# A change to a kernel

A Trainium2 kernel in Tile for eight cores. Each change is traced through the code before it is run; then its result is given, and at the end why.

## The inputs

From the reference program:

~~~python
D_MODEL = 1024
BATCH = 1
SEQ = 1024
DEPTH = 1
HEAD_DIM = 64
FOX_HEADS = 8
DIL_GROUPS = ((128, 1), (512, 4), (2048, 16))
DIL_HEADS_PER_GROUP = 4
DIL_HEADS = DIL_HEADS_PER_GROUP * len(DIL_GROUPS)
D_FF = 4 * D_MODEL
ROPE_THETA = 500000.0
ROPE_DIM = HEAD_DIM // 4
Q_BLOCK = 128
EPS = 1e-6
NEG_INF = -1e30
FOX_W = FOX_HEADS * HEAD_DIM
DIL_W = DIL_HEADS * HEAD_DIM
DIL_OUT_W = DIL_HEADS_PER_GROUP * HEAD_DIM
IN_SPLIT_SIZES = (FOX_W, FOX_W, FOX_W, FOX_HEADS, DIL_W, DIL_W, DIL_W, D_MODEL, D_MODEL)
D_IN = sum(IN_SPLIT_SIZES)
kernel_name = 'hybrid_fox_dilated_gated_block'
_drawn_inputs = setup_float32
def setup_float32(seed: int = 0) -> dict:
    key = jax.random.key(0)
    ks = jax.random.split(key, 12)
    f32 = jnp.float32
    def nrm(k, shape, fan_in):
        return jax.random.normal(k, shape, f32) * (fan_in ** -0.5)
    return {
        'x': jax.random.normal(ks[0], (BATCH, SEQ, D_MODEL), f32),
        'norm_attn_g': 1.0 + 0.02 * jax.random.normal(ks[1], (DEPTH, D_MODEL), f32),
        'w_in': nrm(ks[2], (DEPTH, D_MODEL, D_IN), D_MODEL),
        'b_forget': 2.0 + 0.5 * jax.random.normal(ks[3], (DEPTH, FOX_HEADS), f32),
        'w_branch_a': nrm(ks[4], (DEPTH, FOX_W, D_MODEL), FOX_W),
        'w_branch_b': nrm(ks[5], (DEPTH, DIL_OUT_W, D_MODEL), DIL_OUT_W),
        'w_out': nrm(ks[6], (DEPTH, D_MODEL, D_MODEL), D_MODEL),
        'norm_mlp_g': 1.0 + 0.02 * jax.random.normal(ks[7], (DEPTH, D_MODEL), f32),
        'w_up': nrm(ks[8], (DEPTH, D_MODEL, D_FF), D_MODEL),
        'w_down': nrm(ks[9], (DEPTH, D_FF, D_MODEL), D_FF),
        'norm_final_g': 1.0 + 0.02 * jax.random.normal(ks[10], (D_MODEL,), f32),
    }
def setup_float32(seed=0):
    import zlib
    import numpy as np
    out = dict(_drawn_inputs(seed))
    spreads = {}
    factors = {'norm_attn_g': 6.822, 'norm_mlp_g': 8.932, 'norm_final_g': 8.483}
    for name, (base, spread) in spreads.items():
        noise = np.random.default_rng([zlib.crc32(name.encode()), seed]).standard_normal(out[name].shape)
        drawn = base * np.exp(spread * noise) if base else spread * noise
        out[name] = __import__('jax').numpy.asarray(drawn.astype(out[name].dtype))
    for name, factor in factors.items():
        out[name] = (out[name] * factor).astype(out[name].dtype)
    return out
def setup_inputs():
    return {k: jnp.asarray(v).astype(jnp.bfloat16) for k, v in setup_float32(0).items()}
~~~

## The kernel

This version passes the check below.

~~~python
import numpy as np
import concourse.bass as bass
from concourse import mybir
F32 = mybir.dt.float32
BF16 = mybir.dt.bfloat16
F16 = mybir.dt.float16
ACT = mybir.ActivationFunctionType
ALU = mybir.AluOpType
AX = mybir.AxisListType
NEG = -1.0e30
EPS = 1e-6
NW = 15
GROUPS = [list(range(8))]
def input_shard_spec():
    return {"x": (None, ("core_a", "core_b", "hbm"), None)}
def _np_bf16():
    import ml_dtypes
    return ml_dtypes.bfloat16
def _tables():
    i = np.arange(128)
    tau = np.where(i < 64, 2 * i, 2 * (i - 64) + 1)
    m = np.arange(128)
    out = {}
    out["ident"] = np.eye(128)
    ok = tau[None, :] <= tau[:, None]
    out["fS"] = np.where(ok, 0, NEG)
    out["fT"] = np.where(ok.T, 0, NEG)
    d = m[:, None] - m[None, :]
    g2 = [np.where((d % 8 == 0) & (d + 128 * j >= 0), 0, NEG) for j in (3, 2, 1, 0)]
    g1 = [np.where((d % 2 == 0) & (d + 128 * j >= 0) & (d + 128 * j <= 256), 0, NEG) for j in (0, 1, 2)]
    MS, MT = [], []
    for p in range(2):
        g0 = {}
        for e in (-1, 0, 1):
            diff = (2 * m + p)[:, None] - (128 * e + tau)[None, :]
            g0[e] = np.where((diff >= 0) & (diff <= 128), 0, NEG)
        blocks = g2 + [g0[0], g0[1], g1[0], g1[1], g0[-1], g1[2]]
        MS.append(np.concatenate(blocks, 1))
        MT.append(np.concatenate([b.T for b in blocks], 1))
    out["MS"] = np.stack(MS)
    out["MT"] = np.stack(MT)
    inv = np.power(np.float32(500000.0), -np.arange(8, dtype=np.float32) * 2.0 / 16)
    def cs(t):
        a = (t.astype(np.float32)[..., None] * inv).astype(np.float32)
        c, s_ = np.cos(a), np.sin(a)
        return np.concatenate([c, c, s_, s_], -1).astype(np.float32)
    ropeA = cs(128 * np.arange(8)[None, :] + tau[:, None]).reshape(128, 256)
    ropeB = np.stack([cs(2 * (128 * np.arange(4)[None, :] + m[:, None]) + p).reshape(128, 128) for p in range(2)])
    tri = (tau[:, None] <= tau[None, :]).astype(np.float32)
    return out, np.concatenate([tri, np.ones((128, 128), np.float32), ropeA], 1), ropeB
def kernel(tc, ins, outs):
    nc = tc.nc
    x = ins["x"]
    w_in = ins["w_in"][0].rearrange("(k p) c -> p k c", p=128)
    wa_d = ins["w_branch_a"][0].rearrange("(k p) c -> p k c", p=128)
    wb_d = ins["w_branch_b"][0].rearrange("(k p) c -> p k c", p=128)
    wo_d = ins["w_out"][0].rearrange("(k p) c -> p k c", p=128)
    wu_d = ins["w_up"][0].rearrange("(k p) c -> p k c", p=128)
    wd_d = ins["w_down"][0].rearrange("(k p) c -> p k c", p=128)
    out = outs[0]
    bf = _np_bf16()
    tabs, tri_np, ropeB_np = _tables()
    inl = {k: nc.inline_tensor(np.ascontiguousarray(v.astype(bf)), name="tb_" + k) for k, v in tabs.items()}
    inl_tri = nc.inline_tensor(np.ascontiguousarray(tri_np.astype(np.float32)), name="tb_tri")
    inl_rb = nc.inline_tensor(np.ascontiguousarray(ropeB_np), name="tb_ropeb")
    from contextlib import ExitStack
    st = ExitStack()
    with st:
        cst = st.enter_context(tc.sbuf_pool(name="cst", bufs=1))
        wk = st.enter_context(tc.sbuf_pool(name="wk", bufs=1))
        w8 = st.enter_context(tc.sbuf_pool(name="w8", bufs=NW))
        ps = st.enter_context(tc.psum_pool(name="ps", bufs=2))
        BUFS = {"s": 3, "t": 2, "v": 1, "m": 1, "g": 1}
        def P(tag, name, shape=(128, 512), dt=F32):
            return ps.tile(list(shape), dt, name=name, tag=tag, bufs=BUFS[tag])
        def slot(name, shape, dt=BF16):
            return w8.tile(list(shape), dt, name=name, tag="w")
        ld = nc.sync.dma_start
        st.enter_context(tc.manual_schedule())
        chain = []
        def after(ins, name):
            tc.add_manual_dep(ins.ins, name, mybir.DependencyInfo(mybir.DependencyClass.Sync, mybir.DependencyReason.DATA),
                              reason="pace")
        def bulk(out_, in_, gate=None):
            n = out_.shape[1] // 2
            for h in range(2):
                d = ld(out=out_[:, h * n:(h + 1) * n, :], in_=in_[:, h * n:(h + 1) * n, :])
                if len(chain) >= 2:
                    after(d, chain[-2].ins.name)
                if gate is not None:
                    after(d, gate.ins.name)
                chain.append(d)
        nc.scalar.preload_act_table_set("natural_log_exp_and_others")
        wz = wk.tile([128, 512], BF16, name="wz")
        nc.vector.memset(wz[:], 0.0)
        def warm(n):
            for i in range(n):
                pz = P("t", "pz")
                nc.tensor.matmul(pz[:], wz[:, 0:128], wz[:], start=True, stop=True)
        warm(10)
        xo = cst.tile([128, 1024], BF16, name="xo")
        xv = x[0].rearrange("(i w) d -> w i d", w=2)
        ld(out=xo[0:64, :], in_=xv[0])
        nc.scalar.dma_start(out=xo[64:128, :], in_=xv[1])
        ident = cst.tile([128, 128], BF16, name="ident")
        ld(out=ident[:], in_=inl["ident"][:, :])
        g1v = cst.tile([128, 8], BF16, name="g1v")
        nc.gpsimd.dma_start(out=g1v[:], in_=ins["norm_attn_g"][0].rearrange("(k p) -> p k", p=128))
        pid = nc.sync.partition_id()
        par = pid % 2
        hj = pid // 2
        f64 = pid * 64
        j64 = hj * 64
        QB, KB, VB = 1544, 2312, 3080
        GA = 3848
        WA = slot("WA", [128, 8, 336])
        WB = slot("WB", [128, 8, 448])
        def lw(t, c, off, n=64):
            ld(out=t[:, :, c:c + n], in_=w_in[:, :, bass.ds(off, n)], allow_slow_non_contiguous=True)
        lw(WA, 0, j64 + VB)
        lw(WA, 64, f64 + 1024)
        lw(WA, 128, j64 + KB)
        lw(WA, 192, pid + 1536, 1)
        bfor = cst.tile([128, 1], BF16, name="bfor")
        ld(out=bfor[:], in_=ins["b_forget"][0:1, bass.ds(pid, 1)].to_broadcast([128, 1]))
        hTa = slot("hTa", [128, 4096], F16)
        hTb = slot("hTb", [128, 4096], F16)
        hown = slot("hown", [128, 8, 512], F16)
        HC = [t[:, i * 2048:(i + 1) * 2048].rearrange("p (r f) -> p r f", r=8) for t in (hTa, hTb) for i in range(2)]
        def hk(k, r0, r1):
            return HC[k // 2][:, r0:r1, (k % 2) * 128:(k % 2 + 1) * 128]
        idh = cst.tile([128, 128], F16, name="idh")
        nhalf = cst.tile([128, 1], F32, name="nhalf")
        epsv = cst.tile([128, 1], F32, name="epsv")
        nc.vector.memset(nhalf[:], -0.5)
        nc.vector.memset(epsv[:], EPS)
        QK = cst.tile([128, 5632], F16, name="QK")
        qf, kf, k0 = QK[:, 0:1024], QK[:, 1024:2048], QK[:, 2048:3072]
        k1, k2 = QK[:, 3072:3584], QK[:, 3584:4096]
        qD = QK[:, 4096:5632].rearrange("p (g c) -> p g c", g=3)
        aA = cst.tile([128, 8, 216], F16, name="aA")
        aB = cst.tile([128, 4, 450], F16, name="aB")
        F4 = cst.tile([128, 8, 4], F16, name="F4")
        xrA = wk.tile([128, 8, 65], F32, name="xrA")
        xrB = wk.tile([128, 4, 5, 16], F32, name="xrB")
        zf = wk.tile([128, 8], F32, name="zf")
        one8 = wk.tile([128, 8], F32, name="one8")
        G = nc.gpsimd
        def memsets():
            G.memset(aA[:].rearrange("p r (a c) -> p r a c", a=3)[:, :, 0:2, 64:65], 1.0)
            G.memset(aB[:, :, 384:385], 1.0)
            G.memset(aB[:, :, 449:450], 1.0)
            G.memset(F4[:, :, 0:1], 64.0)
            G.memset(one8[:], 1.0)
        wd = []
        def load_wd(i, gate=None):
            n_, c = i // 4, i % 4
            t = slot("wd%d" % i, [128, 8, 512])
            bulk(t[:], wd_d[:, c * 8:(c + 1) * 8, n_ * 512:(n_ + 1) * 512], gate)
            wd.append(t)
        sq = wk.tile([128, 2], F32, name="sq")
        rs1 = wk.tile([128, 1], F32, name="rs1")
        junk = wk.tile([128, 1024], BF16, name="junk", tag="junk", bufs=2)
        jk0 = wk.tile([128, 1024], BF16, name="jk0", tag="junk", bufs=2)
        nc.scalar.activation(junk[:, 0:512], xo[:, 0:512], ACT.Square, accum_out=sq[:, 0:1])
        nc.vector.tensor_tensor_reduce(jk0[:, 0:512], xo[:, 512:1024], xo[:, 512:1024], 1.0, 0.0, ALU.mult, ALU.add, accum_out=sq[:, 1:2])
        nc.vector.tensor_scalar(sq[:, 1:2], sq[:, 1:2], 1.0 / 1024, EPS, ALU.mult, ALU.add)
        nc.scalar.activation(rs1[:], sq[:, 0:1], ACT.Ln, bias=sq[:, 1:2], scale=1.0 / 1024)
        nc.scalar.activation(rs1[:], rs1[:], ACT.Exp, scale=-0.5)
        g1f = cst.tile([128, 8], F32, name="g1f")
        nc.vector.tensor_copy(g1f[:], g1v[:])
        dg = wk.tile([128, 128], F16, name="dg")
        nc.vector.tensor_scalar(dg[:], ident[:], rs1[:], None, ALU.mult)
        hs_ = wk.tile([128, 8, 128], F16, name="hsend")
        px = [P("s", "px", (128, 4, 128)) for _ in range(2)]
        for k in (0, 1, 4, 5, 2, 3, 6, 7):
            nc.tensor.matmul(px[k // 4][:, k % 4, :], xo[:, k * 128:(k + 1) * 128], dg[:], start=True, stop=True)
        warm(6)
        for c in (0, 1):
            sent = nc.vector.tensor_tensor(hs_[:, 2 * c:2 * c + 2, :], px[0][:, 2 * c:2 * c + 2, :],
                                    g1f[:, 2 * c:2 * c + 2].unsqueeze(2).to_broadcast([128, 2, 128]), ALU.mult)
        for k in range(4, 8):
            nc.scalar.activation(hs_[:, k, :], px[1][:, k % 4, :], ACT.Copy, scale=g1f[:, k:k + 1])
        nc.vector.tensor_copy(idh[:], ident[:])
        nc.vector.memset(QK[64:128, :], 0.0)
        nc.vector.memset(QK[64:68, 0:1024], 64.0)
        nc.vector.memset(QK[64:65, 0:1024], 0.0)
        nc.vector.memset(QK[64:65, 2048:4096], 64.0)
        for c_, o_ in ((208, f64), (272, f64 + 512)):
            d = ld(out=WA[:, :, c_:c_ + 64], in_=w_in[:, :, bass.ds(o_, 64)], allow_slow_non_contiguous=True)
            after(d, sent.ins.name)
        wgb = slot("wgb", [128, 4096])
        wg = wgb[:, 0:2048].rearrange("p (k c) -> p k c", c=256)
        wb = wgb[:, 2048:4096].rearrange("p (k c) -> p k c", c=1024)
        def load_wg(gate):
            for i in range(2):
                d = ld(out=wg[:, :, i * 128:(i + 1) * 128], in_=w_in[:, :, bass.ds(pid * 128 + (GA + i * 1024), 128)])
                after(d, gate.ins.name)
        pAs = [P(t, "pA", (128, 2, 193)) for t in ("s", "t", "v", "m")]
        pqs = [P(t, "pq", (128, 4, 128)) for t in ("t", "g")]
        def evacA(j, part):
            cp = nc.scalar.copy if j % 2 == 0 else nc.vector.tensor_copy
            R = slice(2 * j, 2 * j + 2)
            if part == 0:
                cp(xrA[:, R, :], pAs[j][:, :, 128:193])
            else:
                cp(aA[:, R, :].rearrange("p r (a c) -> p r a c", a=3)[:, :, :, 0:64], pAs[j][:, :, 0:192].rearrange("p r (a c) -> p r a c", a=3))
        def chunkA(c):
            first = None
            for R in range(8):
                for k in (2 * c, 2 * c + 1):
                    i_ = nc.tensor.matmul(pAs[R // 2][:, R % 2, :], hk(k, R, R + 1)[:, 0, :], WA[:, k, 0:193],
                                          start=(k == 0 and R % 2 == 0), stop=(k == 7 and R % 2 == 1))
                    first = first or i_
                if c == 3 and R % 2 == 1:
                    evacA(R // 2, 0)
                    if R < 7:
                        evacA(R // 2, 1)
            return first
        def chunkQ(c):
            for h in range(2):
                for k in (2 * c, 2 * c + 1):
                    nc.tensor.matmul(pqs[h][:], WA[:, k, 208:336], hk(k, 4 * h, 4 * h + 4), start=(k == 0), stop=(k == 7))
        def evacQK(h):
            q_ = pqs[h][:].rearrange("p r t -> p (r t)")
            nc.scalar.mul(qf[0:64, h * 512:(h + 1) * 512], q_[0:64, :], 0.125)
            nc.vector.tensor_copy(kf[0:64, h * 512:(h + 1) * 512], q_[64:128, :])
        pv = nc.gpsimd.partition_id() % 2
        with tc.collective(replica_groups=GROUPS, shared_outs=[hTa[:], hTb[:]], sems=4) as cc:
            sems = cc.sems
            for c in range(4):
                cc.remote_dma_broadcast_einops(HC[c], hs_[:, 2 * c:2 * c + 2, :].rearrange("p k t -> p (k t)"), remote_sem=sems[c],
                                               repeat="R p f -> S p R f")
            memsets()
            for c in range(4):
                cc.wait_inc(sems[c], 16, acquire=[HC[c]])
                G.tensor_copy(hown[:, 2 * c:2 * c + 2, :].rearrange("p k (r i) -> p r k i", i=64),
                              HC[c].rearrange("p r (k t) -> p r k t", k=2)[:, :, :, bass.ds(pv * 64, 64)])
                f_ = chunkA(c)
                if c == 0:
                    load_wg(f_)
                if c >= 1:
                    chunkQ(c - 1)
            chunkQ(3)
        for i, o_ in enumerate((QB, QB + 256, QB + 512, KB + 256, KB + 512, VB + 256, VB + 512)):
            ld(out=WB[:, :, i * 64:(i + 1) * 64], in_=w_in[:, :, bass.ds(j64 + o_, 64)], allow_slow_non_contiguous=True)
        rB = cst.tile([128, 4, 32], F32, name="rB")
        ld(out=rB[:].rearrange("p a b -> p (a b)"), in_=inl_rb[bass.ds(par, 1), :, :].rearrange("o p c -> (o p) c"))
        tri = cst.tile([128, 512], F32, name="tri")
        ld(out=tri[:], in_=inl_tri[:, :])
        def rope(xr, cos, sin, o1, o2, shp, nm, lo, hi):
            A_ = wk.tile(shp, F32, name="rpA" + nm)
            B_ = wk.tile(shp, F32, name="rpB" + nm)
            G.tensor_tensor(A_[:], xr, cos, ALU.mult)
            G.tensor_tensor(B_[:], xr, sin, ALU.mult)
            G.tensor_tensor(o1, lo(A_), hi(B_), ALU.subtract)
            G.tensor_tensor(o2, hi(A_), lo(B_), ALU.add)
        def projB(b):
            pB = [None]
            def part(k0_, k1_):
                if k0_ == 0:
                    pB[0] = P("s", "pB")
                for k in range(k0_, k1_):
                    nc.tensor.matmul(pB[0][:, 0:448], hown[:, k, b * 128:(b + 1) * 128], WB[:, k, :], start=(k == 0), stop=(k == 7))
                if k1_ == 8:
                    nc.scalar.copy(aB[:, b, 0:384], pB[0][:, 0:384])
                    nc.scalar.copy(aB[:, b, 385:449], pB[0][:, 384:448])
                    nc.scalar.copy(xrB[:, b], pB[0][:, 0:320].rearrange("p (h d) -> p h d", d=64)[:, :, 0:16])
                    qk = aB[:, b, 0:320].rearrange("p (h d) -> p h d", d=64)
                    rope(xrB[:, b], rB[:, b, 0:16].unsqueeze(1).to_broadcast([128, 5, 16]),
                         rB[:, b, 16:32].unsqueeze(1).to_broadcast([128, 5, 16]),
                         qk[:, :, 0:8], qk[:, :, 8:16], [128, 5, 16], "b", lambda t: t[:, :, 0:8], lambda t: t[:, :, 8:16])
            return [lambda: part(0, 4), lambda: part(4, 8)]
        fillB = [projB(b) for b in range(4)]
        fS = cst.tile([128, 128], BF16, name="fS")
        fT = cst.tile([128, 128], BF16, name="fT")
        ld(out=fS[:], in_=inl["fS"][:, :])
        ld(out=fT[:], in_=inl["fT"][:, :])
        MS = cst.tile([128, 1280], BF16, name="MS")
        MT = cst.tile([128, 1280], BF16, name="MT")
        ld(out=MS[:], in_=inl["MS"][bass.ds(par, 1), :, :].rearrange("o p c -> (o p) c"))
        ld(out=MT[:], in_=inl["MT"][bass.ds(par, 1), :, :].rearrange("o p c -> (o p) c"))
        wa = slot("wa", [128, 4, 1024])
        bulk(wa[:], wa_d)
        bulk(wb, wb_d)
        wo = []
        for n_ in range(2):
            t = slot("wo%d" % n_, [128, 8, 512])
            bulk(t[:], wo_d[:, :, n_ * 512:(n_ + 1) * 512])
            wo.append(t)
        g2v = cst.tile([128, 8], BF16, name="g2v")
        ld(out=g2v[:], in_=ins["norm_mlp_g"][0].rearrange("(k p) -> p k", p=128))
        gfv = cst.tile([128, 1024], BF16, name="gfv")
        ld(out=gfv[:], in_=ins["norm_final_g"][:].unsqueeze(0).to_broadcast([128, 1024]))
        wu = []
        def load_wu(c, gate=None):
            t = slot("wu%d" % c, [128, 8, 512])
            bulk(t[:], wu_d[:, :, c * 512:(c + 1) * 512], gate)
            wu.append(t)
        for c in range(4):
            load_wu(c)
        load_wu(4)
        load_wu(5)
        az = wk.tile([128, 8], F32, name="az")
        nc.vector.tensor_scalar(zf[:].unsqueeze(2), xrA[:, :, 64:65], bfor[:], None, ALU.add)
        nc.vector.tensor_scalar(az[:], zf[:], -1.0, None, ALU.mult)
        nc.vector.tensor_tensor(az[:], az[:], zf[:], ALU.min)
        nc.scalar.activation(az[:], az[:], ACT.Exp)
        nc.scalar.activation(az[:], az[:], ACT.Ln, bias=1.0)
        lf = wk.tile([128, 8], F32, name="lf")
        nc.vector.scalar_tensor_tensor(lf[:], zf[:], 0.0, az[:], ALU.min, ALU.subtract)
        cs = wk.tile([128, 8], F32, name="cs")
        nc.vector.tensor_tensor_scan(cs[:], one8[:], lf[:], 0.0, ALU.mult, ALU.add)
        nc.vector.tensor_tensor(cs[:], cs[:], lf[:], ALU.subtract)
        evacA(3, 1)
        for h in range(2):
            evacQK(h)
        nc.scalar.preload_act_table_set("exp_and_others")
        rA = tri[:, 256:512].rearrange("p (r c) -> p r c", c=32)
        rope(xrA[:, :, 0:16], rA[:, :, 0:16], rA[:, :, 16:32], aA[:, :, 144:152], aA[:, :, 152:160], [128, 8, 16], "a",
             lambda t: t[:, :, 0:8], lambda t: t[:, :, 8:16])
        pF = P("m", "pF")
        nc.tensor.matmul(pF[:, 0:8], tri[:, 0:128], lf[:], start=True, stop=False)
        nc.tensor.matmul(pF[:, 0:8], tri[:, 128:256], cs[:], start=False, stop=True)
        nF = wk.tile([128, 8], F32, name="nF")
        nc.vector.tensor_scalar(nF[:], pF[:, 0:8], -1.0 / 64, None, ALU.mult)
        for i in range(3):
            nc.vector.tensor_copy(F4[:, :, 1 + i], nF[:])
            if i < 2:
                nc.vector.tensor_tensor(nF[:], nF[:], F4[:, :, 1 + i], ALU.subtract)
        gS = cst.tile([128, 8, 256], F16, name="gS")
        def gates(a, h):
            pg = [None]
            def part(k0_, k1_):
                if k0_ == 0:
                    pg[0] = P("s" if a == 0 else "g", "pg")
                for k in range(k0_, k1_):
                    nc.tensor.matmul(pg[0][:].rearrange("p (s t) -> p s t", s=4), wg[:, k, a * 128:(a + 1) * 128], hk(k, 4 * h, 4 * h + 4), start=(k == 0), stop=(k == 7))
                if k1_ == 8:
                    nc.scalar.activation(gS[:, h * 4:h * 4 + 4, a * 128:(a + 1) * 128], pg[0][:].rearrange("p (s t) -> p s t", s=4), ACT.Tanh, scale=0.5)
            return [lambda: part(0, 4), lambda: part(4, 8)]
        fill = []
        for a in range(2):
            for h in range(2):
                fill += gates(a, h)
            if a == 0:
                for f in fillB:
                    fill += f
        def run_fill(n):
            for _ in range(min(n, len(fill))):
                fill.pop(0)()
        run_fill(2)
        for h in range(2):
            pr = P("t", "pr")
            for b in range(4):
                nc.tensor.matmul(pr[64:68, b * 128:(b + 1) * 128], F4[:, h * 4 + b, :], idh[:], start=True, stop=True)
            (nc.scalar.copy if h else nc.vector.tensor_copy)(kf[64:68, h * 512:(h + 1) * 512], pr[64:68, :])
        run_fill(1)
        def trK0():
            pt0 = P("v", "pt0", (128, 1024), F16)
            for R in range(8):
                nc.tensor.transpose(pt0[0:64, R * 128:(R + 1) * 128], aA[:, R, 144:208], idh[:])
            nc.scalar.copy(k0[0:64, :], pt0[0:64, :])
        def trB1():
            pt1 = P("v", "pt1", (128, 1024), F16)
            pt3 = P("m", "pt3", (128, 1024), F16)
            for b in range(4):
                nc.tensor.transpose(pt1[:, b * 128:(b + 1) * 128], aB[:, b, 0:128], idh[:])
                nc.tensor.transpose(pt3[:, b * 128:(b + 1) * 128], aB[:, b, 128:256], idh[:])
            nc.scalar.mul(qD[0:64, 0, :], pt1[0:64, 0:512], 0.125)
            nc.scalar.mul(qD[0:64, 1, :], pt1[64:128, 0:512], 0.125)
            nc.vector.tensor_scalar(qD[0:64, 2, :], pt3[0:64, 0:512], 0.125, None, ALU.mult)
            nc.vector.tensor_copy(k1[0:64, :], pt3[64:128, 0:512])
        def trB2():
            pt2 = P("v", "pt2", (128, 1024), F16)
            for b in range(4):
                nc.tensor.transpose(pt2[0:64, b * 128:(b + 1) * 128], aB[:, b, 256:320], idh[:])
            nc.vector.tensor_copy(k2[0:64, :], pt2[0:64, 0:512])
        po_cur = {}
        oF = cst.tile([64, 1024], BF16, name="oF")
        oD = cst.tile([64, 512], BF16, name="oD")
        def put_mrow(mx, q_ap, ncol):
            negm = wk.tile([128, 1], F16, name="negm", tag="negm", bufs=4)
            if ncol == 1:
                nc.vector.tensor_scalar(negm[:], mx[:, 0:1], -1.0 / 64, None, ALU.mult)
            elif ncol == 2:
                nc.vector.tensor_scalar(negm[:], mx[:, 0:1], mx[:, 1:2], -1.0 / 64, ALU.max, ALU.mult)
            else:
                nc.vector.tensor_scalar(mx[:, 0:1], mx[:, 0:1], mx[:, 1:2], None, ALU.max)
                nc.vector.tensor_scalar(negm[:], mx[:, 0:1], mx[:, 2:3], -1.0 / 64, ALU.max, ALU.mult)
            return negm
        class Fox:
            def __init__(self, b):
                self.b = b
            def s(self):
                b = self.b
                n = 128 * (b + 1)
                mx = wk.tile([128, 4], F32, name="mx", tag="mx", bufs=4)
                nb_ = 0
                for c0 in range(0, n, 512):
                    w_ = min(512, n - c0)
                    t = P("s", "sf")
                    last = c0 + w_ == n
                    nc.tensor.matmul(t[:, 0:w_], qf[:, b * 128:(b + 1) * 128], kf[:, c0:c0 + w_], start=True, stop=not last)
                    if last:
                        nc.tensor.matmul(t[:, w_ - 128:w_], ident[:], fS[:], start=False, stop=True)
                    nc.vector.reduce_max(mx[:, nb_:nb_ + 1], t[:, 0:w_], axis=AX.X)
                    nb_ += 1
                self.negm = put_mrow(mx, None, nb_)
            def m(self):
                pm = P("m", "pm")
                nc.tensor.matmul(pm[64:65, 0:128], self.negm[:], idh[:], start=True, stop=True)
                nc.scalar.copy(qf[64:65, self.b * 128:(self.b + 1) * 128], pm[64:65, 0:128])
            def t(self):
                b = self.b
                self.p = []
                for c0 in range(0, b + 1, 4):
                    e = min(c0 + 4, b + 1)
                    t = P("t", "sTf")
                    for kt in range(c0, e):
                        o_ = t[:, (kt - c0) * 128:(kt - c0 + 1) * 128]
                        nc.tensor.matmul(o_, kf[:, kt * 128:(kt + 1) * 128], qf[:, b * 128:(b + 1) * 128], start=True, stop=kt != b)
                        if kt == b:
                            nc.tensor.matmul(o_, ident[:], fT[:], start=False, stop=True)
                    pT = wk.tile([128, 512], BF16, name="pT", tag="pT", bufs=8)
                    nc.scalar.activation(pT[:, 0:(e - c0) * 128], t[:, 0:(e - c0) * 128], ACT.Exp)
                    self.p.append(pT)
            def v(self):
                b = self.b
                po = P("v", "poF", (128, 65))
                for kt in range(b + 1):
                    nc.tensor.matmul(po[:], self.p[kt // 4][:, (kt % 4) * 128:(kt % 4 + 1) * 128], aA[:, kt, 72:137],
                                     start=(kt == 0), stop=(kt == b))
                fin_o(po, otF, b)
        otF = wk.tile([128, 8, 64], BF16, name="otF")
        otD = wk.tile([128, 4, 64], BF16, name="otD")
        def fin_o(po, ot, b):
            rc = wk.tile([128, 1], F32, name="rc1", tag="rc1", bufs=4)
            nc.vector.reciprocal(rc[:], po[:, 64:65])
            nc.vector.tensor_scalar(ot[:, b, :], po[:, 0:64], rc[:], None, ALU.mult)
        def flip_o(ot, dst, b0, b1):
            pt = P("s", "pto", (128, 1024), BF16)
            for b in range(b0, b1):
                nc.tensor.transpose(pt[0:64, (b - b0) * 128:(b - b0 + 1) * 128], ot[:, b, :], ident[:])
            nc.vector.tensor_copy(dst[:, b0 * 128:b1 * 128], pt[0:64, 0:(b1 - b0) * 128])
        class Dil:
            def __init__(self, b):
                self.b = b
                g2 = [(k2, (b - j) * 128, 2, aB[:, b - j, 385:450]) for j in range(b, -1, -1)]
                g0 = {e: (k0, (2 * b + e) * 128, 0, aA[:, 2 * b + e, 0:65]) for e in (-1, 0, 1) if 2 * b + e >= 0}
                g1 = {j: (k1, (b - j) * 128, 1, aB[:, b - j, 320:385]) for j in range(min(b, 2) + 1)}
                it = g2 + [g0[0], g0[1], g1[0]]
                if b >= 1:
                    it += [g1[1], g0[-1]]
                if b >= 2:
                    it += [g1[2]]
                self.it = it
                self.m0 = (3 - b) * 128
            def chunks(self):
                for c0 in range(0, len(self.it), 4):
                    yield c0, self.it[c0:c0 + 4]
            def s(self):
                b = self.b
                mx = wk.tile([128, 4], F32, name="mx", tag="mx", bufs=4)
                nb_ = 0
                for c0, its in self.chunks():
                    t = P("s", "sd")
                    w_ = 128 * len(its)
                    for i, (kk, ko, g, vv) in enumerate(its):
                        nc.tensor.matmul(t[:, i * 128:(i + 1) * 128], qD[:, g, b * 128:(b + 1) * 128], kk[:, ko:ko + 128], start=True, stop=True)
                    jk = wk.tile([128, 512], BF16, name="jk", tag="junk", bufs=2)
                    nc.vector.tensor_tensor_reduce(jk[:, 0:w_], t[:, 0:w_], MS[:, self.m0 + c0 * 128:self.m0 + c0 * 128 + w_], 1.0, -3.0e38,
                                                   ALU.add, ALU.max, accum_out=mx[:, nb_:nb_ + 1])
                    nb_ += 1
                self.negm = put_mrow(mx, None, nb_)
            def m(self):
                pm = P("m", "pmD")
                nc.tensor.matmul(pm[64:65, 0:128], self.negm[:], idh[:], start=True, stop=True)
                nc.scalar.copy(qD[64:65, :, self.b * 128:(self.b + 1) * 128], pm[64:65, 0:128].unsqueeze(1).to_broadcast([1, 3, 128]))
            def t(self):
                b = self.b
                self.p = []
                for c0, its in self.chunks():
                    t = P("t", "sTd")
                    w_ = 128 * len(its)
                    for i, (kk, ko, g, vv) in enumerate(its):
                        mo = self.m0 + (c0 + i) * 128
                        nc.tensor.matmul(t[:, i * 128:(i + 1) * 128], kk[:, ko:ko + 128], qD[:, g, b * 128:(b + 1) * 128],
                                         start=True, stop=False)
                        nc.tensor.matmul(t[:, i * 128:(i + 1) * 128], ident[:], MT[:, mo:mo + 128], start=False, stop=True)
                    pT = wk.tile([128, 512], BF16, name="pT", tag="pT", bufs=8)
                    nc.scalar.activation(pT[:, 0:w_], t[:, 0:w_], ACT.Exp)
                    self.p.append(pT)
            def v(self):
                b = self.b
                po = P("v", "poD", (128, 65))
                n = len(self.it)
                for i, (kk, ko, g, vv) in enumerate(self.it):
                    nc.tensor.matmul(po[:], self.p[i // 4][:, (i % 4) * 128:(i % 4 + 1) * 128], vv, start=(i == 0), stop=(i == n - 1))
                fin_o(po, otD, b)
        def a2a(dst, src):
            with tc.collective(replica_groups=GROUPS, shared_outs=[dst], sems=1) as cc:
                (recv,) = cc.sems
                cc.remote_dma_broadcast_einops(dst, src, remote_sem=recv, rearrange="R p S f -> S p R f")
                cc.wait_inc(recv, 16, acquire=[dst])
        gR = cst.tile([128, 8, 256], F16, name="gR")
        rF = cst.tile([64, 8, 128], BF16, name="rF")
        rD = cst.tile([64, 8, 64], BF16, name="rD")
        pkF = wk.tile([128, 4, 128], BF16, name="pkF")
        def pack_f():
            rFv = rF[:].rearrange("p (i a) f -> p i a f", a=2)
            nc.vector.tensor_copy(pkF[64:128], rFv[:, :, 1])
            nc.vector.tensor_copy(pkF[0:64], rFv[:, :, 0])
        items = [Fox(b) for b in range(8)] + [Dil(b) for b in (3, 2, 1, 0)]
        N_ = len(items)
        ys = []
        def ya_part(h):
            t = P("s", "ya", (128, 4, 128))
            for r in range(4):
                c = (h * 4 + r) * 128
                for k in range(4):
                    nc.tensor.matmul(t[:, r, :], wa[:, k, c:c + 128], pkF[:, k, :], start=(k == 0), stop=(k == 3))
            ys.append(t)
        id2 = cst.tile([128, 128], BF16, name="id2")
        G.tensor_scalar(id2[:], ident[:], 2.0, None, ALU.mult)
        pos = []
        def seeds():
            for h in range(2):
                t = P("t", "pw", (128, 4, 128))
                for r in range(4):
                    c = (h * 4 + r) * 128
                    nc.tensor.matmul(t[:, r, :], xo[:, c:c + 128], id2[:], start=(r == 0), stop=False)
                pos.append(t)
        pre = {5: trK0, 7: lambda: (trB1(), trB2()), 8: lambda: flip_o(otF, oF, 0, 4), 10: lambda: flip_o(otF, oF, 4, 8),
               13: lambda: flip_o(otD, oD, 1, 4)}
        for i in range(N_ + 2):
            if 1 <= i < N_ + 1:
                items[i - 1].m()
            if i < N_:
                items[i].s()
            if i in pre:
                pre[i]()
            run_fill(2 if i < 3 else 1)
            if i == 11:
                pack_f()
            if i == 12:
                ya_part(0)
            if 2 <= i:
                items[i - 2].v()
            if 1 <= i < N_ + 1:
                items[i - 1].t()
            if i == 10:
                a2a(rF[:], oF[:].rearrange("p (s f) -> p s f", s=8))
            if i == 11:
                run_fill(99)
                a2a(gR[:], gS[:])
        flip_o(otD, oD, 0, 1)
        a2a(rD[:], oD[:].rearrange("p (s f) -> p s f", s=8))
        ya_part(1)
        seeds()
        m1 = wk.tile([128, 8, 128], BF16, name="m1", tag="xt", bufs=3)
        m2 = wk.tile([128, 8, 128], BF16, name="m2", tag="xt", bufs=3)
        mixT = wk.tile([128, 8, 128], BF16, name="mixT", tag="xt", bufs=3)
        pkD = wk.tile([128, 2, 128], BF16, name="pkD")
        rDv = rD[:].rearrange("p (i a w) f -> p i a w f", a=2, w=2)
        pkDv = pkD[:].rearrange("p i (w f) -> p i w f", w=2)
        def gate(dst, h, a, t):
            hs = slice(h * 4, h * 4 + 4)
            nc.vector.scalar_tensor_tensor(dst[:, hs], gR[:, hs, a * 128:(a + 1) * 128], 1.0, t[:], ALU.add, ALU.mult)
        gate(m1, 0, 0, ys[0])
        for i in range(2):
            nc.scalar.copy(pkDv[0:64, i], rDv[:, i, 0])
            got = nc.vector.tensor_copy(pkDv[64:128, i], rDv[:, i, 1])
        gate(m1, 1, 0, ys[1])
        load_wu(6, got)
        load_wu(7, got)
        for i in range(3):
            load_wd(i)
        for h in range(2):
            t = P("s", "yb", (128, 4, 128))
            for r in range(4):
                c = (h * 4 + r) * 128
                for k in range(2):
                    nc.tensor.matmul(t[:, r, :], wb[:, k, c:c + 128], pkD[:, k, :], start=(k == 0), stop=(k == 1))
            hs = slice(h * 4, h * 4 + 4)
            gate(m2, h, 1, t)
            nc.vector.tensor_tensor(mixT[:, hs], m1[:, hs], m2[:, hs], ALU.add)
        load_wd(3)
        for kh in range(2):
            for r in range(8):
                t = pos[r // 4]
                for k in range(kh * 4, kh * 4 + 4):
                    nc.tensor.matmul(t[:, r % 4, :], wo[r // 4][:, k, (r % 4) * 128:(r % 4 + 1) * 128], mixT[:, k, :], start=False, stop=(k == 7 and r % 4 == 3))
        x1g = wk.tile([128, 8, 128], BF16, name="x1g", tag="xt", bufs=3)
        x1h = wk.tile([128, 8, 128], F16, name="x1h", tag="xt", bufs=3)
        g2h = cst.tile([128, 8], F32, name="g2h")
        nc.vector.tensor_scalar(g2h[:], g2v[:], 0.5, None, ALU.mult)
        for h in range(2):
            hs = slice(h * 4, h * 4 + 4)
            nc.vector.tensor_tensor(x1g[:, hs], pos[h][:], g2h[:, hs].unsqueeze(2).to_broadcast([128, 4, 128]), ALU.mult)
            nc.scalar.mul(x1h[:, hs], pos[h][:], 0.5)
        for i in range(4, 7):
            load_wd(i)
        uT = slot("uT", [128, 32, 128])
        x1t = wk.tile([128, 1024], F32, name="x1t", tag="f4", bufs=2)
        ss2 = wk.tile([128, 1], F32, name="ss2")
        r2 = wk.tile([128, 1], F32, name="r2")
        pus = {}
        def up(c, k0_, k1_):
            if k0_ == 0:
                pus[c] = P("s", "pu", (128, 4, 128))
            for f in range(4):
                for k in range(k0_, k1_):
                    nc.tensor.matmul(pus[c][:, f, :], wu[c][:, k, f * 128:(f + 1) * 128], x1g[:, k, :], start=(f == 0 and k == 0), stop=(f == 3 and k == 7))
        up(0, 0, 4)
        up(1, 0, 4)
        for c in range(8):
            up(c, 4 if c < 2 else 0, 8)
            pu = pus[c]
            ur = wk.tile([128, 4, 128], F32, name="ur", tag="rc", bufs=2)
            nc.scalar.activation(ur[:], pu[:], ACT.Relu)
            nc.vector.tensor_tensor(uT[:, c * 4:c * 4 + 4, :], ur[:], ur[:], ALU.mult)
            if c == 1:
                load_wd(7)
                pt = P("g", "ptx", (128, 1024), F16)
                for r in range(8):
                    nc.tensor.transpose(pt[:, r * 128:(r + 1) * 128], x1h[:, r, :], idh[:])
                nc.vector.tensor_copy(x1t[:], pt[:])
                junk = wk.tile([128, 1024], BF16, name="junk", tag="junk", bufs=2)
                nc.scalar.activation(junk[:], x1t[:], ACT.Square, accum_out=ss2[:])
                nc.vector.tensor_scalar(ss2[:], ss2[:], 1.0 / 1024, EPS, ALU.mult, ALU.add)
                nc.vector.reciprocal(r2[:], ss2[:])
        ally0 = slot("ally0", [128, 8, 512])
        ally1 = slot("ally1", [128, 8, 512])
        rall = cst.tile([128, 8, 1], F32, name="rall")
        ss3 = wk.tile([128, 3], F32, name="ss3")
        r3 = wk.tile([128, 1], F32, name="r3")
        sd = wk.tile([128, 1024], BF16, name="sd", tag="xt", bufs=3)
        x2 = wk.tile([128, 1024], F32, name="x2", tag="f4", bufs=2)
        pieces = [(0, 512), (512, 384), (896, 128)]
        a1 = ally1[:].rearrange("p r c -> p (r c)")
        dsts = [ally0[:], a1[:, 0:3072].rearrange("p (r c) -> p r c", r=8), a1[:, 3072:4096].rearrange("p (r c) -> p r c", r=8)]
        nc.scalar.preload_act_table_set("natural_log_exp_and_others")
        with tc.collective(replica_groups=GROUPS, shared_outs=[ally0[:], ally1[:], rall[:]], sems=4) as cc:
            sems = cc.sems
            for j, (c0, w_) in enumerate(pieces):
                pd = P("t", "pd")
                for f in range(32):
                    t = wd[(c0 // 512) * 4 + f // 8]
                    nc.tensor.matmul(pd[:, 0:w_], uT[:, f, :], t[:, f % 8, c0 % 512:c0 % 512 + w_], start=(f == 0), stop=(f == 31))
                nc.vector.scalar_tensor_tensor(x2[:, c0:c0 + w_], pd[:, 0:w_], r2[:], x1t[:, c0:c0 + w_], ALU.mult, ALU.add)
                junk = wk.tile([128, 1024], BF16, name="junk", tag="junk", bufs=2)
                nc.scalar.activation(junk[:, 0:w_], x2[:, c0:c0 + w_], ACT.Square, accum_out=ss3[:, j:j + 1])
                nc.vector.tensor_tensor(sd[:, c0:c0 + w_], x2[:, c0:c0 + w_], gfv[:, c0:c0 + w_], ALU.mult)
                if j == 1:
                    nc.vector.tensor_scalar(ss3[:, 0:1], ss3[:, 0:1], ss3[:, 1:2], 1.0 / 1024, ALU.add, ALU.mult)
                    nc.vector.tensor_scalar(ss3[:, 0:1], ss3[:, 0:1], EPS, None, ALU.add)
                if j == 2:
                    nc.scalar.activation(r3[:], ss3[:, 2:3], ACT.Ln, bias=ss3[:, 0:1], scale=1.0 / 1024)
                    nc.scalar.activation(r3[:], r3[:], ACT.Exp, scale=-0.5)
                cc.remote_dma_broadcast_einops(dsts[j], sd[:, c0:c0 + w_], remote_sem=sems[j], repeat="R p f -> S p R f")
            cc.remote_dma_broadcast_einops(rall[:], r3[:], remote_sem=sems[3], repeat="R p f -> S p R f")
            for j in range(3):
                cc.wait_inc(sems[j], 16, acquire=[dsts[j]])
            cc.wait_inc(sems[3], 16, acquire=[rall[:]])
        ov = out[0].rearrange("(s i w) d -> w i s d", i=64, w=2)
        ys = [slot("y0", [128, 4, 1024]), slot("y1", [128, 4, 1024])]
        done = 0
        for R in range(8):
            y = ys[R // 4][:, R % 4, :]
            rs = rall[:, R, :]
            nc.vector.tensor_scalar(y[:, 0:512], ally0[:, R, :], rs, None, ALU.mult)
            nc.scalar.activation(y[:, 512:896], dsts[1][:, R, :], ACT.Copy, scale=rs)
            nc.vector.tensor_scalar(y[:, 896:1024], dsts[2][:, R, :], rs, None, ALU.mult)
            if R in (0, 1, 3, 5, 7):
                for w in range(2):
                    (nc.gpsimd.dma_start if w else ld)(out=ov[w][:, done:R + 1, :], in_=ys[R // 4][w * 64:(w + 1) * 64, done % 4:R % 4 + 1, :])
                done = R + 1
~~~

## The check

Each version is built for the chip and then run in the instruction-level simulator with its race detector on. The run must end, and the outputs must be finite and agree with the reference within bounds. A version can fail by a data race, a semaphore race, a deadlock, NaN or inf, wrong values, a read of memory that it has not written, or a refusal by the build. The simulator fills memory that was never written with NaN and refuses most reads of bytes that still belong to an earlier tile. Tile gives a tile its slot at its first write; tiles of one tag take their slots in the order in which the code first writes them, while other ready work may be reordered; a deadlock over slots is found when the kernel is built. The race detector takes semaphore waits and drains, with what follows from them, as order. Queue order serves between TensorE's matmuls and transposes, except in the row-tile case below; on another engine it does not order a compute instruction's write after an earlier compute instruction's read, whatever the distance. It also counts as data races, when nothing orders them, two engines on one PSUM bank and 32-partition quadrant, reads included; two matmuls from different row tiles of one tiling mode into one bank and quadrant; and two Pool instructions in which different Q7 cores both read or both write the same 16 partitions, the cores being counted from each operand's start partition. A wait on an engine's compute instruction covers its earlier compute instructions. Most reads of SBUF or PSUM bytes last written under another tensor's name are refused, padding included.

## Change 1, to the kernel above

~~~diff
--- before.py
+++ after.py
@@ -175,7 +175,7 @@
         px = [P("s", "px", (128, 4, 128)) for _ in range(2)]
         for k in (0, 1, 4, 5, 2, 3, 6, 7):
             nc.tensor.matmul(px[k // 4][:, k % 4, :], xo[:, k * 128:(k + 1) * 128], dg[:], start=True, stop=True)
-        warm(6)
+        warm(14)
         for c in (0, 1):
             sent = nc.vector.tensor_tensor(hs_[:, 2 * c:2 * c + 2, :], px[0][:, 2 * c:2 * c + 2, :],
                                     g1f[:, 2 * c:2 * c + 2].unsqueeze(2).to_broadcast([128, 2, 128]), ALU.mult)
@@ -239,9 +239,8 @@
                 f_ = chunkA(c)
                 if c == 0:
                     load_wg(f_)
-                if c >= 1:
-                    chunkQ(c - 1)
-            chunkQ(3)
+            chunkQ(0)
+            chunkQ(1)
         for i, o_ in enumerate((QB, QB + 256, QB + 512, KB + 256, KB + 512, VB + 256, VB + 512)):
             ld(out=WB[:, :, i * 64:(i + 1) * 64], in_=w_in[:, :, bass.ds(j64 + o_, 64)], allow_slow_non_contiguous=True)
         rB = cst.tile([128, 4, 32], F32, name="rB")
@@ -312,13 +311,6 @@
         cs = wk.tile([128, 8], F32, name="cs")
         nc.vector.tensor_tensor_scan(cs[:], one8[:], lf[:], 0.0, ALU.mult, ALU.add)
         nc.vector.tensor_tensor(cs[:], cs[:], lf[:], ALU.subtract)
-        evacA(3, 1)
-        for h in range(2):
-            evacQK(h)
-        nc.scalar.preload_act_table_set("exp_and_others")
-        rA = tri[:, 256:512].rearrange("p (r c) -> p r c", c=32)
-        rope(xrA[:, :, 0:16], rA[:, :, 0:16], rA[:, :, 16:32], aA[:, :, 144:152], aA[:, :, 152:160], [128, 8, 16], "a",
-             lambda t: t[:, :, 0:8], lambda t: t[:, :, 8:16])
         pF = P("m", "pF")
         nc.tensor.matmul(pF[:, 0:8], tri[:, 0:128], lf[:], start=True, stop=False)
         nc.tensor.matmul(pF[:, 0:8], tri[:, 128:256], cs[:], start=False, stop=True)
@@ -328,6 +320,15 @@
             nc.vector.tensor_copy(F4[:, :, 1 + i], nF[:])
             if i < 2:
                 nc.vector.tensor_tensor(nF[:], nF[:], F4[:, :, 1 + i], ALU.subtract)
+        chunkQ(2)
+        chunkQ(3)
+        evacA(3, 1)
+        for h in range(2):
+            evacQK(h)
+        nc.scalar.preload_act_table_set("exp_and_others")
+        rA = tri[:, 256:512].rearrange("p (r c) -> p r c", c=32)
+        rope(xrA[:, :, 0:16], rA[:, :, 0:16], rA[:, :, 16:32], aA[:, :, 144:152], aA[:, :, 152:160], [128, 8, 16], "a",
+             lambda t: t[:, :, 0:8], lambda t: t[:, :, 8:16])
         gS = cst.tile([128, 8, 256], F16, name="gS")
         def gates(a, h):
             pg = [None]
@@ -349,13 +350,12 @@
         def run_fill(n):
             for _ in range(min(n, len(fill))):
                 fill.pop(0)()
-        run_fill(2)
         for h in range(2):
             pr = P("t", "pr")
             for b in range(4):
                 nc.tensor.matmul(pr[64:68, b * 128:(b + 1) * 128], F4[:, h * 4 + b, :], idh[:], start=True, stop=True)
             (nc.scalar.copy if h else nc.vector.tensor_copy)(kf[64:68, h * 512:(h + 1) * 512], pr[64:68, :])
-        run_fill(1)
+        run_fill(2)
         def trK0():
             pt0 = P("v", "pt0", (128, 1024), F16)
             for R in range(8):
@@ -372,7 +372,7 @@
             nc.vector.tensor_scalar(qD[0:64, 2, :], pt3[0:64, 0:512], 0.125, None, ALU.mult)
             nc.vector.tensor_copy(k1[0:64, :], pt3[64:128, 0:512])
         def trB2():
-            pt2 = P("v", "pt2", (128, 1024), F16)
+            pt2 = P("s", "pt2", (128, 1024), F16)
             for b in range(4):
                 nc.tensor.transpose(pt2[0:64, b * 128:(b + 1) * 128], aB[:, b, 256:320], idh[:])
             nc.vector.tensor_copy(k2[0:64, :], pt2[0:64, 0:512])
@@ -531,7 +531,7 @@
                     c = (h * 4 + r) * 128
                     nc.tensor.matmul(t[:, r, :], xo[:, c:c + 128], id2[:], start=(r == 0), stop=False)
                 pos.append(t)
-        pre = {5: trK0, 7: lambda: (trB1(), trB2()), 8: lambda: flip_o(otF, oF, 0, 4), 10: lambda: flip_o(otF, oF, 4, 8),
+        pre = {5: trK0, 7: lambda: (trB1(), trB2()), 6: lambda: flip_o(otF, oF, 0, 4), 10: lambda: flip_o(otF, oF, 4, 8),
                13: lambda: flip_o(otD, oD, 1, 4)}
         for i in range(N_ + 2):
             if 1 <= i < N_ + 1:
@@ -540,7 +540,7 @@
                 items[i].s()
             if i in pre:
                 pre[i]()
-            run_fill(2 if i < 3 else 1)
+            run_fill(2 if i < 4 else 1)
             if i == 11:
                 pack_f()
             if i == 12:
@@ -557,7 +557,6 @@
         flip_o(otD, oD, 0, 1)
         a2a(rD[:], oD[:].rearrange("p (s f) -> p s f", s=8))
         ya_part(1)
-        seeds()
         m1 = wk.tile([128, 8, 128], BF16, name="m1", tag="xt", bufs=3)
         m2 = wk.tile([128, 8, 128], BF16, name="m2", tag="xt", bufs=3)
         mixT = wk.tile([128, 8, 128], BF16, name="mixT", tag="xt", bufs=3)
@@ -586,6 +585,7 @@
             gate(m2, h, 1, t)
             nc.vector.tensor_tensor(mixT[:, hs], m1[:, hs], m2[:, hs], ALU.add)
         load_wd(3)
+        seeds()
         for kh in range(2):
             for r in range(8):
                 t = pos[r // 4]
~~~

### Trace

1. Hunks in order.
 - `warm(6)` becomes `warm(14)`: more unread `pz` tiles of tag "t".
 - The four `chunkQ` calls: 0 and 1 move after the chunkA loop, still inside the collective; 2 and 3 move out of it. They write `pqs` (tags "t" and "g") and read `WA` and `HC`.
 - `evacA(3, 1)`, `evacQK`, the table preload and the A rope move from before `pF` to after the F4 loop. They touch `pAs[3]` (tag "m"), `aA`, `qf` and `kf`.
 - `run_fill(2)` before the `pr` loop is dropped, and `run_fill(1)` after it becomes 2.
 - `pt2` goes from tag "v" to tag "s".
 - `flip_o(otF, oF, 0, 4)` goes from trip 8 to trip 6.
 - The loop's fill is 2 for `i < 4` instead of `i < 3`.
 - `seeds()` moves after `load_wd(3)`: tag "t", tiles `pos`.

2. `warm(14)`. Each `pz` is written by one matmul and read by nobody. Tag "t" has two slots, so each slot is reused after the earlier matmul, on the same engine. `wz` was memset before. The growth is in time only.

3. `chunkQ`. For c = 0 the matmul carries `start=(k == 0)`; for c = 3, k = 7 closes. The order 0, 1, 2, 3 is preserved, so the accumulation groups remain correct. Could the flags of another group clear their bits? `pqs[0]` and `pqs[1]` have a bank each, and `pAs` has others: "s", "t", "v" and "m". Tag "t" holds `pAs[1]` and `pqs[0]`, its two slots, both after the last `pz`. `pF`, written between `chunkQ(1)` and `chunkQ(2)`, is tag "m", another bank. The Trainium skill's PSUM page gives a first matmul's clearing the reach of its own bank and the quadrants it writes, so no open Q sum is hurt. `chunkQ(2)` reads HC[2] after `cc.wait_inc(sems[2], 16, acquire=[HC[2]])`, and `gates` also reads `hk` after the block. This closes.

4. The moved block against tag "m". `BUFS` gives `"m": 1`. `pAs = [P(t, "pA", ...) for t in ("s", "t", "v", "m")]` makes `pAs[3]` the holder of the only "m" slot from its first matmul, at R = 6 in `chunkA(0)`.
 Its readers follow from chunkA with c == 3. At R = 1: `evacA(0, 0)`, `evacA(0, 1)`. At R = 3 and 5: the same for 1 and 2. At R = 7: `evacA(3, 0)` only, because of `if R < 7`. So `evacA(3, 1)` is the last reader of `pAs[3]`, and it now stands after the F4 loop.

5. Next tile of tag "m": `pF = P("m", "pF")`, first written by `nc.tensor.matmul(pF[:, 0:8], tri[:, 0:128], lf[:], ...)`. This comes in code before `evacA(3, 1)`. The write needs the slot, and the slot is released only after every accessor of `pAs[3]`, `evacA(3, 1)` included. Which engine runs that copy? `cp = nc.scalar.copy if j % 2 == 0 else nc.vector.tensor_copy`; j = 3 gives VectorE.
 On VectorE, in code order, stand:
 - `nc.vector.tensor_tensor(cs...)`;
 - `nc.vector.tensor_scalar(nF[:], pF[:, 0:8], ...)`, which reads `pF`;
 - three F4 copies and two subtracts on `nF`;
 - `evacA(3, 1)`.

 So `pF` on TensorE waits for the slot, the slot waits for `evacA(3, 1)`, and that copy stands in VectorE's queue behind `nF`, which waits for `pF`. TensorE is held as well: `chunkQ(2)` stands behind `pF`.

6. Can anything break that cycle? `evacA(3, 1)` itself needs only `pAs[3]` complete and its target columns of `aA` free, so it would be ready early. A scheduler that moves ready work could lift it ahead of `nF`. However, the kernel enters `st.enter_context(tc.manual_schedule())` before any of these lines, and the name says that the written order is the schedule. The body of that call is not printed. Under written order the VectorE queue is strict FIFO by the skill's TensorE page, so nothing behind `nF` can overtake it. The cycle then stands on every run and is a slot cycle of the kind found at build.

7. `evacQK` and the "t" slots. `pr = P("t", "pr")` is first written after `evacQK(0)` reads `pqs[0]` and after `evacA(1, 1)`, both earlier in code. `kf[64:68]` is written after the early memset of `QK[64:128, :]`. No second cycle is found here.

8. Fill counts. `fill` holds 4 + 8 + 4 = 16 parts. New: 2 before the loop, then 2 each at i = 0..3 gives 10, i = 4 gives 11, i = 5 gives 12, i = 6 gives 13. Old: 3, then 6 by i = 2, then 10 by i = 3, 11, 12, 13. The twelve parts that finish `aB` are done before `trB1` at i = 7. `gS` is finished by `run_fill(99)` at i = 11. Equal where it matters.

9. `flip_o(otF, oF, 0, 4)` at trip 6. `items[i - 2].v()` runs after `pre` in a trip; by the end of trip 5, `items[3].v()` has written `otF[:, 3, :]`. Blocks 0 to 3 are present. `pto` is an "s" tile, read at once. After i = 5 no `pB` or gate part is left open (12 is a multiple of two), so three "s" slots serve two `sf` tiles and `pto`.

10. `pt2` in "s": 1024 fp16 is 2 KiB, one bank. Its reader `nc.vector.tensor_copy(k2[0:64, :], ...)` follows at once, before `Dil` uses `k2` at trip 8.

11. `seeds()` later: `pos` is filled before the `wo` matmuls, which carry `start=False`, and `start=(r == 0)` opens each bank. No "t" tile lies between the last `sTd` and it. `xo` and `id2` persist. Sound.

12. Weighing. All places but one close. The moved `evacA(3, 1)` sits behind the first write of the next tile in a one-slot tag, and on the engine that must first read that new tile. That is met at build and precedes any value check. The forecast is a deadlock; the doubt left is whether the manual schedule permits the ready copy to be lifted.

Verdict before the run: it deadlocks (chance of passing: 8 in 100).

### Result

The version deadlocked.

~~~text
concourse.bass_interp.DeadlockException: Deadlock detected!
Tile pF_402 (needed by I-403, InstMatmult from kernel.py::315) is waiting for a slot of tag 'm' of pool 'ps' (bufs=1); all of that tag's slots are held by pA_233.
If the tiles on a line above must be live at the same time, raise bufs= for their tag or give some of them another tag.
Core 0, ins I-404, InstMatmult from kernel.py::316 deadlocked waiting for instruction I-403, InstMatmult from kernel.py::315 to start in instruction I-404
Core 0, ins I-406, InstTensorScalarPtr from kernel.py::318 deadlocked waiting for instruction I-404, InstMatmult from kernel.py::316 to complete in instruction I-406
Core 0, ins I-407, InstTensorCopy from kernel.py::320 deadlocked waiting for instruction I-406, InstTensorScalarPtr from kernel.py::318 to complete in instruction I-407
Core 0, ins I-408, InstTensorTensor from kernel.py::322 deadlocked waiting for instruction I-407, InstTensorCopy from kernel.py::320 to complete in instruction I-408
Core 0, ins I-408, InstTensorTensor from kernel.py::322 deadlocked waiting for instruction I-406, InstTensorScalarPtr from kernel.py::318 to complete in instruction I-408
Core 0, ins I-409, InstTensorCopy from kernel.py::320 deadlocked waiting for instruction I-408, InstTensorTensor from kernel.py::322 to complete in instruction I-409
Core 0, ins I-410, InstTensorTensor from kernel.py::322 deadlocked waiting for instruction I-409, InstTensorCopy from kernel.py::320 to complete in instruction I-410
Core 0, ins I-410, InstTensorTensor from kernel.py::322 deadlocked waiting for instruction I-408, InstTensorTensor from kernel.py::322 to complete in instruction I-410
Core 0, ins I-411, InstTensorCopy from kernel.py::320 deadlocked waiting for instruction I-410, InstTensorTensor from kernel.py::322 to complete in instruction I-411
Core 0, ins I-412, InstMatmult from kernel.py::223 deadlo
~~~

## Trying a fix

Step 5 of the trace found it: `pF_402`, needed by I-403, lacks the one "m" slot held by `pA_233`, `pAs[3]`; I-404 to I-411 queue behind. The repair must put `evacA(3, 1)`, that tile's last reader, back before `pF`; raising `bufs` would spend another bank.

~~~diff
--- before.py
+++ after.py
@@ -312,4 +312,5 @@
         nc.vector.tensor_tensor_scan(cs[:], one8[:], lf[:], 0.0, ALU.mult, ALU.add)
         nc.vector.tensor_tensor(cs[:], cs[:], lf[:], ALU.subtract)
+        evacA(3, 1)
         pF = P("m", "pF")
         nc.tensor.matmul(pF[:, 0:8], tri[:, 0:128], lf[:], start=True, stop=False)
@@ -323,5 +324,4 @@
         chunkQ(2)
         chunkQ(3)
-        evacA(3, 1)
         for h in range(2):
             evacQK(h)
~~~

The copy now frees the "m" slot before `pF` needs it, at the place it held in the passing version, and the A rope still follows it. `evacQK` stays late safely: `pqs[0]` is read before the second `pr`, `pqs[1]` before the first "g" gate tile. The risk is a hidden fault in the moved `flip_o`, `pt2` or `seeds()`; each has its inputs written and slots free, so a pass is likely. Chance of passing: 88 in 100.

The patched version passed the check.

The run confirms that moving `evacA(3, 1)` back above `pF` cures the deadlock; it was not run on a chip. No hunk was tested alone, so the run proves none separately. The patch gives up delaying that one copy past the F4 loop, while the rest stays. The try's "raising `bufs` would spend another bank" is false: the `BUFS` counts already sum to eight, so no bank is left. Its "must" is too strict: `pF` on tag "v", whose holder `pAs[2]` has all its reads placed before `pF`, would by the same slot rule also break this cycle; that was not run.

## Why change 1 failed

The rule is the slot rule: Tile frees a slot only after the last accessor of the tile in it. When no other slot of the tag is free or can come free, that accessor must not wait for the tag's next tile, whether through data or behind other work in its engine's queue. `evacA(3, 1)` needs no data from `pF`; it waits only behind `nF` in VectorE's queue. The guard `if R < 7` and the `"m": 1` entry in `BUFS` make the rule bite here. Before the change, `evacA(3, 1)` stood ahead of `pF`, and that order protected these lines.

On a chip. The build stops while the instructions are being ordered, so no program exists and nothing reaches a chip.

The trace in hindsight. The forecast was right, and for the right cause. Steps 4 and 5 decided it and hold.

In step 8 the total of 16 parts and the new counts hold: 2, then 10 after i = 3 and 12 after i = 5. Its old "6 by i = 2" is wrong as a running total: the old path gives 3 + 6 = 9 after i = 2, then 10. The sixteenth part, which completes `gS`, runs at i = 9 on both paths, so `run_fill(99)` at i = 11 finds nothing left. Neither slip touches the verdict.

Step 6 rested on the name of `manual_schedule()`, whose body is not printed; the result settles that the ready copy was not lifted ahead of `nF`. Steps 7 to 11 closed other moves. The patched version keeps all of those and puts back only `evacA(3, 1)`; its pass bears out, for the simulator, that together they bring no fault.

To carry over. When a block holding the last accessor of a tile is moved under a fixed schedule, check whether a later tile that needs its slot is now first written before that accessor in the code, and whether anything the accessor waits for, its own engine's queue included, needs the new tile. One-slot tags meet this soonest, but any tag whose slots are all held can.
